# A change to a kernel

A Trainium2 kernel in raw Bass. Each change is traced through the code before it is run; then its result is given, and at the end why.

## The inputs

From the reference program:

~~~python
D_MODEL = 1024
BATCH = 1
SEQ = 256
DEPTH = 2
N_A_LAYERS = DEPTH // 2
N_B_LAYERS = DEPTH - N_A_LAYERS
MLSTM_HEADS = 4
MLSTM_INNER = 2 * D_MODEL
MLSTM_HEAD_DIM = MLSTM_INNER // MLSTM_HEADS
CONV_WIDTH = 4
MLSTM_CHUNK = 128
ATTN_HEADS = 16
ATTN_HEAD_DIM = D_MODEL // ATTN_HEADS
MOBA_BLOCK = 256
MOBA_TOPK = 3
MOBA_QCHUNK = 32
N_EXPERTS = 16
N_GROUPS = 4
EXPERTS_PER_GROUP = N_EXPERTS // N_GROUPS
MOE_TOPK = 2
D_FF_EXPERT = 512
MOE_ROW_BLOCK = 256
DEEPNORM_ALPHA = (2.0 * DEPTH) ** 0.25
DEEPNORM_BETA = (8.0 * DEPTH) ** -0.25
LN_EPS = 1e-5
N_MOD_PER_LAYER = 6
DEPTH_2 = 4
CHUNK = 64
N_MIXERS = 3
EPS = 1e-6
POOL_WINDOWS = (2, 4, 8, 16)
N_POOL_GROUPS = len(POOL_WINDOWS)
POOL_GROUP = D_MODEL // N_POOL_GROUPS
SB_HEAD_DIM = 64
SB_HEADS = D_MODEL // SB_HEAD_DIM
Q_BLOCK = 128
S5_GROUP = 16
S5_GROUPS = D_MODEL // S5_GROUP
S5_STATE = 64
S5_DT_MIN = 1e-3
S5_DT_MAX = 1e-1
MEM_LEN = 256
XA_HEADS = 4
XA_HEAD_DIM = D_MODEL // XA_HEADS
CONV_WIDTH_2 = 3
def setup_inputs(seed=0):
    out = dict(first_inputs(seed))
    for name, value in second_inputs(seed + 1).items():
        if name != "x":
            out[name + "_2"] = value
    return out
def setup_inputs(seed=0):
    import zlib
    import numpy as np
    out = dict(_drawn_inputs(seed))
    spreads = {}
    factors = {'a_gn_g': 8.0,
     'a_skip': 8.0,
     'pool_scale_2': 2.833,
     's5_a_re_2': 64.0,
     's5_a_im_2': 38.192,
     's5_log_dt_2': 38.888,
     's5_b_re_2': 53.048,
     's5_b_im_2': 53.584,
     's5_c_re_2': 54.856,
     's5_c_im_2': 53.768,
     'xa_norm_g_2': 8.0,
     'mem_norm_g_2': 8.0,
     'ffn_conv_b_2': 5.161,
     'final_norm_g_2': 7.629}
    for name, (base, spread) in spreads.items():
        noise = np.random.default_rng([zlib.crc32(name.encode()), seed]).standard_normal(out[name].shape)
        drawn = base * np.exp(spread * noise) if base else spread * noise
        out[name] = __import__('jax').numpy.asarray(drawn.astype(out[name].dtype))
    for name, factor in factors.items():
        out[name] = (out[name] * factor).astype(out[name].dtype)
    return out
~~~

## The kernel

This version passes the check below. Parts that the changes do not touch are left out, as marked.

~~~python
from contextlib import ExitStack
import numpy as np
import concourse.bass as bass
from concourse import mybir
F32 = mybir.dt.float32
F32R = mybir.dt.float32r
ALU = mybir.AluOpType
ACT = mybir.ActivationFunctionType
AX = mybir.AxisListType
P = 128
T = 256
TT = T // P
D = 1024
KD = D // P
# ... lines 15 to 17 left out
RMS_EPS = 1e-6
MH = 4
MI = 2 * D
MD = MI // MH
AH = 16
AD = D // AH
NE = 16
# ... lines 25 to 29 left out
SG = 64
SP = 64
SC = D // SG
NT5 = SG // 2
XH = 4
XD = D // XH
FF = ((8 * D // 3 + 127) // 128) * 128
# ... lines 37 to 43 stand in the diff
TWO_PI_LO = 2.0 * float(np.pi) - 6.28125
ROUND_MAGIC = 12582912.0
COLS = [("c", 8), ("b_ada", 112), ("a_conv_w", 64), ("a_conv_b", 16), ("a_gn_g", 16), ("a_skip", 16),
# ... lines 47 to 55 left out
CONST_AT = {}
NCONST = 0
for _name, _n in CONSTS:
    CONST_AT[_name] = NCONST
    NCONST += _n
def constants():
    out = np.zeros((P, NCONST), np.float32)
    i, j = np.arange(P)[:, None], np.arange(T)[None, :]
    def put(name, v):
        out[:, CONST_AT[name]:CONST_AT[name] + v.shape[1]] = v
# ... lines 66 to 76 left out
    put("prio16", np.broadcast_to(np.arange(16, 0, -1.0), (P, 16)))
    put("prio4", np.broadcast_to(np.arange(4, 0, -1.0), (P, 4)))
    return out
# ... lines 80 to 96 stand in the diff
            if isinstance(w, list):
                for x in w:
                    wait(x)
                return
            sem, value = w() if callable(w) else w
# ... lines 102 to 110 stand in the diff
            ins = emit(eng)
# ... lines 112 to 117 stand in the diff
    def __getitem__(self, key):
        return Split(self.hi[key], self.lo[key])
def build(nc, A, out, upto, plan=None):
    ctx = ExitStack()
    with ctx:
        def sb(name, shape):
            return ctx.enter_context(nc.sbuf_tensor(name, shape, F32))
        nsem = [0]
        def sem(name):
            nsem[0] += 1
            return ctx.enter_context(nc.semaphore(name))
        ring = [sb(f"ring{i}", [P, SLOT]) for i in range(NSLOT)]
        parts = [ctx.enter_context(nc.sbuf_tensor(f"parts{i}", [P, 2, SLOT], F32R)) for i in range(NSPLIT)]
        X = sb("X", [P, TT, D])
        CONST = sb("CONST", [P, NCONST])
        COL = sb("COL", [P, NCOLS])
        SHARED = sb("SHARED", [P, 4096])
        ROWG = sb("ROWG", [P, D])
# ... lines 136 to 141 left out
        STAT = sb("STAT", [P, 64])
        with nc.sbuf_tensor("ARENA_R", [P, NARENA], F32R) as ARENA_R:
            pass
        ARENA = sb("ARENA", [P, NARENA])
        RT = sb("RT", [P, D])
# ... lines 147 to 149 left out
        banks = [ctx.enter_context(nc.psum_tensor(f"bank{i}", [P, 512], F32)) for i in range(8)]
        PE = Queue(sem("pe_done"), False)
        DV = Queue(sem("vector_done"), True)
        AC = Queue(sem("scalar_done"), True)
        LD = Queue(sem("weights_queue"), False)
        ML = Queue(sem("misc_queue"), False)
        def const(name, n=None):
            a = CONST_AT[name]
            return CONST[:, a:a + (n or dict(CONSTS)[name])]
        def col(name, j=0, n=1):
            a = COL_AT[name] + j
            return COL[:, a:a + n]
# ... lines 162 to 169 left out
        def arena(*shape, at=None, whole=None):
            n = int(np.prod(shape))
            a = arena_at[0] if at is None else at
            if at is None:
                arena_at[0] += n
            assert arena_at[0] <= NARENA, arena_at[0]
            v = (ARENA if whole is None else whole)[:, a:a + n]
            if len(shape) == 2:
                v = v.rearrange("p (a b) -> p a b", a=shape[0])
            elif len(shape) == 3:
                v = v.rearrange("p (a b c) -> p a b c", a=shape[0], b=shape[1])
            return v
# ... lines 182 to 185 left out
        slot_sem = [sem(f"slot{i}") for i in range(NSLOT)]
        units = []
        raw_free, part_free, part_ready = {}, {}, {}
# ... lines 189 to 192 left out
        def split_unit(n):
            src, _ = plan[n]
            m = split_no[n] = len(split_no)
# ... lines 196 to 204 stand in the diff
            k = src.shape[1]
            dst = raw_view(n, src)
            freed = (lambda: raw_free[n - NSLOT]) if n >= NSLOT else None
            LD.add(lambda e: e.dma_start(dst.rearrange("p (k n) -> p k n", k=k), src)
                   .then_inc(slot_sem[n % NSLOT], 16), freed, signal=False)
# ... lines 210 to 214 left out
            if not split:
                return n, dst.rearrange("p (k n) -> p k n", k=k), (slot_sem[n % NSLOT], 16 * (n // NSLOT + 1))
# ... lines 217 to 228 left out
        def small(dst, src, *waits):
            s = sem(f"small{nsem[0]}")
            ML.add(lambda e: e.dma_start(dst, src).then_inc(s, 16), *waits, signal=False)
# ... lines 232 to 234 left out
        bank_free = [None] * 8
        turn = [0]
        def rot():
            turn[0] = (turn[0] + 1) % 4
            return 4 + turn[0]
        def mm(o, l, r, k, K, *waits, signal=False):
            if isinstance(l, Split):
                PE.add(lambda e: e.matmul(o, l.hi, r.hi, start=(k == 0), stop=False), *waits, signal=False)
                PE.add(lambda e: e.matmul(o, l.hi, r.lo, start=False, stop=False), signal=False)
                return PE.add(lambda e: e.matmul(o, l.lo, r.hi, start=False, stop=(k == K - 1)), signal=signal)
            return PE.add(lambda e: e.matmul(o, l, r, start=(k == 0), stop=(k == K - 1)), *waits, signal=signal)
        def transposes(b, pairs, *waits):
            for n, (at, src) in enumerate(pairs):
                m, w = src.shape[0], src.shape[1]
                o = banks[b][0:w, at:at + m]
                tok = PE.add(lambda e, o=o, src=src, m=m: e.transpose(o, src, ident[0:m, 0:m]),
                             *((list(waits) + [bank_free[b]]) if n == 0 else ()), signal=(n == len(pairs) - 1))
            return tok
        flip = [0]
        def affine(o, i, scale, bias, *waits, on=None):
# ... lines 255 to 257 left out
            if on == "A":
                return AC.add(lambda e: e.activation(o, i, ACT.Identity, bias=0.0 if bias is None else bias,
                                                     scale=scale), *waits)
# ... lines 261 to 263 left out
        def copy(o, i, *waits, on=None):
            if on is None:
                flip[0] ^= 1
                on = "AD"[flip[0]]
            if on == "A":
                return AC.add(lambda e: e.copy(o, i), *waits)
            return DV.add(lambda e: e.tensor_copy(o, i), *waits)
        def tt(o, a, b, op, *waits):
            return DV.add(lambda e: e.tensor_tensor(o, a, b, op), *waits)
        def ts(o, a, s1, s2, op0, op1=None, *waits):
            if s2 is None:
                return DV.add(lambda e: e.tensor_scalar(o, a, s1, None, op0), *waits)
            return DV.add(lambda e: e.tensor_scalar(o, a, s1, s2, op0, op1), *waits)
        def stt(o, a, s, b, op0, op1, *waits, acc=None):
            if acc is None:
                return DV.add(lambda e: e.scalar_tensor_tensor(o, a, s, b, op0, op1), *waits)
            return DV.add(lambda e: e.scalar_tensor_tensor(o, a, s, b, op0, op1, accum_out=acc), *waits)
        def act(o, i, f, *waits, bias=0.0, scale=1.0, acc=None):
            return AC.add(lambda e: e.activation(o, i, f, bias=bias, scale=scale, accum_out=acc), *waits)
        def bank2(b):
            return banks[b][:, :].rearrange("p (a t) -> p a t", a=2)
        def to_channels(w, src, nk, n_out, evac, ready, n0=0):
# ... lines 286 to 296 left out
        def to_tokens(w, src, nk, first, last, ready, k0=0):
            tok = None
            for t in range(TT):
                for h in range(2):
                    b = 2 * t + h
                    for k in range(nk):
                        fresh, end = first and k == 0, last and k == nk - 1
                        tok = mm(banks[b][:, :], src[:, k0 + k, t * P:(t + 1) * P], w[:, k, h * 512:(h + 1) * 512],
                                 0 if fresh else 1, 2 if end else 9,
                                 *([ready] + ([bank_free[b]] if fresh else []) if k == 0 else []),
                                 signal=(k == nk - 1))
                    acc_tok[b] = tok
            return tok
        def split_out(dst, src, scale, *waits):
            t = act(dst.hi, src, ACT.Identity, *waits, scale=scale)
            return stt(dst.lo, src, scale, dst.hi.bitcast(F32), ALU.mult, ALU.subtract, t, *waits)
        def stats(t, *waits):
            bn = STAT[:, 8 + 12 * t:20 + 12 * t].rearrange("p (a b) -> p a b", a=2)
            for h in range(2):
                DV.add(lambda e, h=h: e.bn_stats(bn[:, h, :], X[:, t, h * 512:(h + 1) * 512]), *waits)
            return DV.add(lambda e: e.bn_aggr(STAT[:, 2 * t:2 * t + 2],
                                              STAT[:, 8 + 12 * t:20 + 12 * t].rearrange("p (a b) -> p a b", a=2)))
        def inv_sqrt(o, v, eps, *waits):
            tok = ts(o, v, 1.0, eps, ALU.mult, ALU.add, *waits)
            tok = act(o, o, ACT.Sqrt, tok)
            return DV.add(lambda e: e.reciprocal(o, o), tok)
        def layer_norm(t, g_ready):
            tok = stats(t)
            inv_sqrt(STAT[:, 4 + t:5 + t], STAT[:, 2 * t + 1:2 * t + 2], LN_EPS, tok)
            ts(X[:, t, :], X[:, t, :], STAT[:, 2 * t:2 * t + 1], STAT[:, 4 + t:5 + t], ALU.subtract, ALU.mult)
# ... lines 327 to 344 stand in the diff
                for k in range(0, KD, 4):
                    b = rot()
                    tok = transposes(b, [(j * P, src[:, t, (k + j) * P:(k + j + 1) * P]) for j in range(4)],
# ... lines 348 to 410 left out
        def modulated(scale, shift, tmp, dst, also=None):
# ... lines 412 to 424 left out
        def mlstm():
# ... lines 426 to 486 left out
            E, S, ST = arena(3 * P), arena(3 * P), arena(3 * P)
            m, bn = arena(16), arena(TT * 6)
            for h in range(MH):
# ... lines 490 to 496 left out
                src = xc[:, 4 * h:4 * h + 4, :]
# ... lines 498 to 502 left out
                for t in range(TT):
                    b = rot()
                    for k in range(4):
                        tok = mm(banks[b][:, :], xm[:, 4 * h + k, 3 + t * P:3 + (t + 1) * P], wv[:, k, :], k, 4,
                                 arrived, bank_free[b], signal=(k == 3))
# ... lines 508 to 513 stand in the diff
                for n, (tq, tk) in enumerate(((0, 0), (1, 1), (1, 0))):
                    for k in range(4):
                        stok = mm(banks[bs][:, n * P:(n + 1) * P], q[:, k, tq * P:(tq + 1) * P],
# ... lines 517 to 568 left out
            z_free = [None, None]
            def evac_z(n, b, tok):
                i = (n // 2) % 2
                z = RT[:, 512 * i:512 * i + 512].rearrange("p (a t) -> p a t", a=2)
                t1 = act(z, bank2(b), ACT.Silu, tok, z_free[i])
# ... lines 574 to 579 left out
            for s in range(8):
                n, w, arrived = take(rows_of(A["a_w_out"], 2 * s, 2), split=False)
                give(n, to_tokens(w, xc, 2, s == 0, s == 7, [arrived, zr], k0=2 * s))
# ... lines 583 to 591 stand in the diff
            h_ready = [DV.last()]
            b = rot()
            for t in range(TT):
# ... lines 595 to 598 left out
            pr, sel, w1, w2, comb = (arena(TT, NE) for _ in range(5))
# ... lines 600 to 663 left out
            def down(e_):
                i = e_ % 2
                for s in range(2):
                    n, w, arrived = take(rows_of(A["moe_w_down"][layer, e_], 2 * s, 2))
                    hid_free[i] = to_tokens(w, HID[i], 2, e_ == 0 and s == 0, e_ == NE - 1 and s == 1,
                                            [arrived, down_ready[e_]], k0=2 * s)
                    give(n, hid_free[i])
            down_ready = {}
# ... lines 672 to 677 stand in the diff
            return residual(2 * layer + 1, A["ln_g"][layer, 1], A["ln_b"][layer, 1])
        def project_heads(dst, w, c0, scale, src, ready, on=None):
            toks = []
# ... lines 681 to 687 left out
        def project_values(dst, w, c0, src, ready):
            toks = []
# ... lines 690 to 702 left out
            return toks
        def out_product(w, src, ready):
            for s in range(4):
# ... lines 706 to 711 stand in the diff
                    s = slice(h * 512, (h + 1) * 512)
                    b = 2 * t + h
                    tok = tt(X[:, t, s], X[:, t, s], banks[b][:, :], ALU.add, acc_tok[b])
                    bank_free[b] = tok
# ... lines 716 to 723 stand in the diff
            o = arena2(KD, T, at=2 * KD * T)
            tmp = arena(KD, T, at=arena_at[0])
            h_ready = channels(X, modulated(7, 6, tmp, HT, also=(tmp, KVH, 13, 12)), x_done)
            h_ready = [DV.last(), AC.last()]
# ... lines 728 to 783 stand in the diff
            p0 = AD * (h % 2)
            o = banks[b][p0:p0 + AD, :]
            vh = [v_[:, s, h * AD:(h + 1) * AD] for s in range(TT)]
            mm(o[:, 0:P], vh[0], PT[:, 0:P], 0, 1, tok, bank_free[b])
            mm(o[:, P:T], vh[0], PT[:, P:T], 0, 2)
            return mm(o[:, P:T], vh[1], PT[:, T:3 * P], 1, 2, signal=True)
        def normed(gain, layer, x_done, dst):
            xn = arena(TT, D)
            row_ready = small(ROWG[:, :], row(A[gain][layer]), rowg_read[0])
            toks = rms(X, xn, row_ready, x_done)
# ... lines 794 to 800 left out
        def pool_mixer(layer, j, x_done):
# ... lines 802 to 820 left out
            for t in range(TT):
                for g in range(4):
                    b = 2 * t + g // 2
                    for k in range(2):
                        ready = mm(banks[b][:, (g % 2) * T:(g % 2 + 1) * T], pt[:, 2 * g + k, t * P:(t + 1) * P],
# ... lines 826 to 835 left out
        def stick_breaking(layer, x_done):
            fence()
            HT = arena2(KD, T)
            h_ready = normed("mix_norm_g_2", layer, x_done, HT)()
            q, k_, v_, o = arena(KD, T), arena(KD, T), arena(TT, D), arena2(KD, T)
            w = A["sb_w_qkv_2"][0]
# ... lines 842 to 899 stand in the diff
            fence()
            HT = arena(KD, T)
            h_ready = normed("mix_norm_g_2", layer, x_done, HT)()
# ... lines 903 to 906 left out
            br, bi, cr, ci = (arena(NT5, 2 * SC) for _ in range(4))
# ... lines 908 to 911 left out
            dt, x, th, r, cs, sn, er, em, sh, nr, ni, rd, cor, coi, u1, u2 = tm
# ... lines 913 to 943 left out
            tt(cor, cor, rd, ALU.mult)
            tt(coi, ni, are, ALU.mult)
# ... lines 946 to 964 stand in the diff
                    b = rot()
                    tok = transposes(b, [(j * P, src[:, 4 * (k + j):4 * (k + j) + 4, :].rearrange("p a b -> p (a b)"))
# ... lines 967 to 1024 stand in the diff
                    n, w, arrived = take(cols_of(A["s5_w_glu_2"][0], c0 + h * 256, 256), split=False)
                    for t in range(TT):
# ... lines 1027 to 1034 left out
                x_done = tt(X[:, :, s], X[:, :, s], rt, ALU.add)
            return [x_done, x_done]
        def cross(layer, x_done):
            fence()
            MG, HT = arena2(KD, T), arena2(KD, T)
# ... lines 1040 to 1044 left out
            q, k_, v_ = arena(KD, T), arena(KD, T), arena(TT, D)
            ready = project_heads(k_, A["xa_wkv_2"][layer], 0, 1.0, MG, m_ready)
            vready = project_values(v_, A["xa_wkv_2"][layer], D, MG, m_ready)
            h_ready = move()
# ... lines 1049 to 1051 left out
            E, ET = arena(XH, TT, T, at=4096), [arena(2, T, at=6144 + 512 * i) for i in range(2)]
            sm = arena(4 * XH, at=7168)
            s_tok, p_tok, et_free = {}, {}, [None, None]
            for h in range(XH):
                for t in range(TT):
# ... lines 1057 to 1082 stand in the diff
            return add_acc()
        def ffn(layer, x_done):
            fence()
            HT = arena2(KD, T)
            h_ready = normed("ffn_norm_g_2", layer, x_done, HT)()
# ... lines 1088 to 1090 left out
            U = [arena(2, 2 + T) for _ in range(4)]
            CV = [arena(2, T) for _ in range(2)]
            for u in U:
# ... lines 1094 to 1113 stand in the diff
                give(n, to_channels(wg, HT, KD, 2, evac(2 * i + 1, CV[i], KF + 2 * s, None), [arrived, h_ready]))
                t3 = act(CV[i], CV[i], ACT.Silu, u_free[2 * i + 1])
                n, wv, arrived = take(cols_of(w_up, s * 256, 256))
# ... lines 1117 to 1133 left out
        x_done = mlstm()
        steps = []
# ... lines 1136 to 1167 left out
        done = small(out.rearrange("(t p) n -> p t n", p=P), X[:, :, :], DV.last())
# ... lines 1169 to 1229 left out
    _, units = program(None)
    nc, _ = program(units)
# ... lines 1232 to 1234 left out
~~~

## The check

Each version is built for the chip and then run in the instruction-level simulator with its race detector on. The run must end, and the outputs must be finite and agree with the reference within bounds. A version can fail by a data race, a semaphore race, a deadlock, NaN or inf, wrong values, a read of memory that it has not written, or a refusal by the build. The simulator fills memory that was never written with NaN and refuses most reads of bytes that still belong to an earlier tile.

## Change 1, to the kernel above

~~~diff
--- before.py
+++ after.py
@@ -37,7 +37,7 @@
 KF = FF // P
 NSLOT = 5
 NSPLIT = 3
-NARENA = 16900
+NARENA = 17000
 SLOT = 2048
 NEG = 1e30
 TWO_PI_HI = 6.28125
@@ -80,17 +80,18 @@
 class Queue:
     def __init__(self, sem, chained):
         self.sem, self.chained, self.steps, self.count = sem, chained, [], 0
-    def add(self, emit, *waits, signal=True):
-        self.steps.append((waits, emit, signal))
+        self.lag = 0
+    def add(self, emit, *waits, signal=True, alone=False):
+        self.steps.append((waits, emit, signal, None if alone else self.lag))
         if signal:
             self.count += 1
         return (self.sem, self.count)
     def hold(self, *waits):
-        self.steps.append((waits, None, False))
+        self.steps.append((waits, None, False, None))
     def last(self):
         return (self.sem, self.count)
     def run(self, eng):
-        met, done = {}, 0
+        met, done, chain = {}, 0, []
         def wait(w):
             if w is None:
                 return
@@ -102,9 +103,9 @@
             if value > 0 and met.get(id(sem), 0) < value:
                 met[id(sem)] = value
                 eng.wait_ge(sem, value)
-        for waits, emit, signal in self.steps:
-            if self.chained:
-                wait((self.sem, done))
+        for waits, emit, signal, lag in self.steps:
+            if self.chained and lag is not None and len(chain) > lag:
+                wait((self.sem, chain[-1 - lag]))
             wait(list(waits))
             if emit is None:
                 continue
@@ -112,6 +113,8 @@
             if signal:
                 ins.then_inc(self.sem, 1)
                 done += 1
+                if lag is not None:
+                    chain.append(done)
 class Split:
     def __init__(self, hi, lo):
         self.hi, self.lo = hi, lo
@@ -196,9 +199,10 @@
             w, p = raw_view(n, src), parts[m % NSPLIT]
             size = w.shape[1]
             t = AC.add(lambda e: e.copy(p[:, 0, 0:size], w), (slot_sem[n % NSLOT], 16 * (n // NSLOT + 1)),
-                       part_free.get(m - NSPLIT))
+                       part_free.get(m - NSPLIT), alone=True)
             raw_free[n] = part_ready[n] = DV.add(
-                lambda e: e.tensor_tensor(p[:, 1, 0:size], w, p[:, 0, 0:size].bitcast(F32), ALU.subtract), t)
+                lambda e: e.tensor_tensor(p[:, 1, 0:size], w, p[:, 0, 0:size].bitcast(F32), ALU.subtract), t,
+                alone=True)
         def take(src, split=True):
             n = len(units)
             units.append((src, split))
@@ -327,18 +331,16 @@
             tt(X[:, t, :], X[:, t, :], ROWG[:, :], ALU.mult, *g_ready)
             return tt(X[:, t, :], X[:, t, :], ROWB[:, :], ALU.add)
         def rms(src, dst, gain, x_done):
-            toks = []
+            c = STAT[:, 32:34]
             for t in range(TT):
-                c = STAT[:, 32 + t:33 + t]
-                tok = act(RT[:, :], src[:, t, :], ACT.Square, x_done[t], DV.last(), acc=c)
-                tok = ts(c, c, 1.0 / D, RMS_EPS, ALU.mult, ALU.add, tok)
-                tok = act(c, c, ACT.Sqrt, tok)
-                DV.add(lambda e, c=c: e.reciprocal(c, c), tok)
-                if gain is None:
-                    toks.append(ts(dst[:, t, :], src[:, t, :], c, None, ALU.mult))
-                else:
-                    toks.append(stt(dst[:, t, :], src[:, t, :], c, ROWG[:, :], ALU.mult, ALU.mult, gain))
-            return toks
+                tok = act(RT[:, :], src[:, t, :], ACT.Square, x_done[t], acc=c[:, t:t + 1])
+            tok = ts(c, c, 1.0 / D, RMS_EPS, ALU.mult, ALU.add, tok)
+            tok = act(c, c, ACT.Sqrt, tok)
+            DV.add(lambda e: e.reciprocal(c, c), tok)
+            if gain is None:
+                return [ts(dst[:, t, :], src[:, t, :], c[:, t:t + 1], None, ALU.mult) for t in range(TT)]
+            return [stt(dst[:, t, :], src[:, t, :], c[:, t:t + 1], ROWG[:, :], ALU.mult, ALU.mult, gain)
+                    for t in range(TT)]
         def channels(src, move, x_done):
             toks = []
             for t in range(TT):
@@ -508,6 +510,8 @@
                     bank_free[b] = copy(v[:, t, :], banks[b][:, :], tok)
                     r["all"].append(bank_free[b])
                 give(n, tok)
+                if h < 3:
+                    ada(3 + h)
                 bg, bs = rot(), rot()
                 gtok = mm(banks[bg][:, 0:T], ident[0:MH, h:h + 1].broadcast_to([MH, P]), GR[0:MH, :], 0, 1,
                           bank_free[bg], signal=True)
@@ -583,9 +587,6 @@
             return residual(0, A["ln_g"][0, 0], A["ln_b"][0, 0])
         def moe(layer, x_done):
             v = 6 * layer + 3
-            ada(v)
-            ada(v + 1)
-            ada(v + 2)
             fence()
             H, HT = arena(KD, T), arena2(KD, T)
             h_ready = channels(X, modulated(v + 1, v, H, HT), x_done)
@@ -672,6 +673,8 @@
             for e_ in range(NE):
                 up(e_)
                 down_ready[e_] = hid_ready[e_ % 2]
+                if layer == 0 and 1 <= e_ <= 8:
+                    ada(5 + e_)
                 if e_:
                     down(e_ - 1)
             down(NE - 1)
@@ -706,6 +709,7 @@
                 n, v, arrived = take(rows_of(w, 2 * s, 2))
                 give(n, to_tokens(v, src, 2, s == 0, s == 3, [arrived, ready], k0=2 * s))
         def add_acc():
+            act(STAT[:, 40:41], STAT[:, 41:42], ACT.Sqrt)
             toks = []
             for t in range(TT):
                 for h in range(2):
@@ -716,8 +720,6 @@
                 toks.append(tok)
             return toks
         def moba(x_done):
-            for v in (6, 7, 8, 12, 13):
-                ada(v)
             fence()
             HT, KVH = arena2(KD, T), arena2(KD, T)
             q, k_, v_ = arena(KD, T), arena(KD, T), arena(TT, D)
@@ -728,56 +730,68 @@
             ready = project_heads(k_, A["b_w_kv"], 0, 1.0, KVH, h_ready)
             ready += project_values(v_, A["b_w_kv"], D, KVH, h_ready)
             ready += project_heads(q, A["b_wq"], 0, AD ** -0.5, HT, h_ready)
-            NB = 3
+            NB = 4
             DV.hold(PE.last())
             AC.hold(PE.last())
             E, ET = ([arena(3 * P, at=3 * P * (NB * j + i)) for i in range(NB)] for j in range(2))
             sm = arena(4 * NB, at=6 * NB * P)
-            e_free, et_free, s_tok, s_bank = [None] * NB, [None] * NB, {}, {}
-            def scores(h):
-                b = h % 4
-                p0 = AD * (h % 2)
-                qh, kh = q[p0:p0 + AD, h // 2, :], k_[p0:p0 + AD, h // 2, :]
-                mm(banks[b][:, 0:P], qh[:, 0:P], kh[:, 0:P], 0, 1, ready, bank_free[b])
-                s_tok[h] = mm(banks[b][:, P:3 * P], qh[:, P:T], kh[:, 0:T], 0, 1, signal=True)
-            def soft(h):
-                i, b = h % NB, h % 4
-                slope = 2.0 ** (-8.0 * (h + 1) / AH)
-                c = sm[:, 4 * i:4 * i + 4]
-                dist = CONST[:, CONST_AT["dist0"]:CONST_AT["dist0"] + 3 * P]
-                bank_free[b] = stt(E[i], dist, -slope, banks[b][:, 0:3 * P], ALU.mult, ALU.add, s_tok[h], e_free[i])
-                parts = (slice(0, P), slice(P, 3 * P))
-                for t, s in enumerate(parts):
-                    tok = DV.add(lambda e, t=t, s=s: e.tensor_reduce(c[:, t:t + 1], E[i][:, s], AX.X, ALU.max,
-                                                                     negate=True))
-                for t, s in enumerate(parts):
-                    t2 = act(E[i][:, s], E[i][:, s], ACT.Exp, tok, bias=c[:, t:t + 1], acc=c[:, 2 + t:3 + t])
-                DV.add(lambda e: e.reciprocal(c[:, 2:4], c[:, 2:4]), t2)
-                for t, s in enumerate(parts):
-                    tok = ts(E[i][:, s], E[i][:, s], c[:, 2 + t:3 + t], None, ALU.mult)
-                return tok
-            o_bank = {}
-            def values(h, p_tok):
-                i = h % NB
+            dist = CONST[:, CONST_AT["dist0"]:CONST_AT["dist0"] + 3 * P]
+            parts_ = (slice(0, P), slice(P, 3 * P))
+            e_free, et_free, s_tok, p_tok, et_tok = [None] * NB, [None] * NB, {}, {}, {}
+            def pair(g):
+                return (2 * g, 2 * g + 1)
+            def scores(g):
+                for h in pair(g):
+                    b, p0 = h % 4, AD * (h % 2)
+                    qh, kh = q[p0:p0 + AD, h // 2, :], k_[p0:p0 + AD, h // 2, :]
+                    mm(banks[b][:, 0:P], qh[:, 0:P], kh[:, 0:P], 0, 1, ready, bank_free[b])
+                    s_tok[h] = mm(banks[b][:, P:3 * P], qh[:, P:T], kh[:, 0:T], 0, 1, signal=True)
+            def soft(g):
+                DV.hold(DV.last())
+                AC.hold(AC.last())
+                DV.lag = AC.lag = 1
+                col_of = lambda h: sm[:, 4 * (h % NB):4 * (h % NB) + 4]
+                for h in pair(g):
+                    slope = 2.0 ** (-8.0 * (h + 1) / AH)
+                    bank_free[h % 4] = stt(E[h % NB], dist, -slope, banks[h % 4][:, 0:3 * P], ALU.mult, ALU.add,
+                                           s_tok[h], e_free[h % NB])
+                m_tok = {}
+                for t, s in enumerate(parts_):
+                    for h in pair(g):
+                        m_tok[h] = DV.add(lambda e, h=h, t=t, s=s: e.tensor_reduce(
+                            col_of(h)[:, t:t + 1], E[h % NB][:, s], AX.X, ALU.max, negate=True))
+                x_tok = {}
+                for t, s in enumerate(parts_):
+                    for h in pair(g):
+                        c = col_of(h)
+                        x_tok[h] = act(E[h % NB][:, s], E[h % NB][:, s], ACT.Exp, m_tok[h], bias=c[:, t:t + 1],
+                                       acc=c[:, 2 + t:3 + t])
+                for h in pair(g):
+                    DV.add(lambda e, h=h: e.reciprocal(col_of(h)[:, 2:4], col_of(h)[:, 2:4]), x_tok[h])
+                for t, s in enumerate(parts_):
+                    for h in pair(g):
+                        p_tok[h] = ts(E[h % NB][:, s], E[h % NB][:, s], col_of(h)[:, 2 + t:3 + t], None, ALU.mult)
+                DV.lag = AC.lag = 0
+            def turn_p(g):
+                for h in pair(g):
+                    i, b = h % NB, rot()
+                    e_free[i] = transposes(b, [(n * P, E[i][:, n * P:(n + 1) * P]) for n in range(3)], p_tok[h])
+                    bank_free[b] = et_tok[h] = copy(ET[i], banks[b][:, 0:3 * P], e_free[i], et_free[i], on="A")
+            def values(g):
                 b = rot()
-                e_free[i] = transposes(b, [(n * P, E[i][:, n * P:(n + 1) * P]) for n in range(3)], p_tok)
-                bank_free[b] = tok = copy(ET[i], banks[b][:, 0:3 * P], e_free[i], et_free[i], on="A")
-                if h % 2 == 0:
-                    o_bank[0] = rot()
-                b = o_bank[0]
-                et_free[i] = attend(b, h, v_, ET[i], tok)
-                if h % 2:
-                    bank_free[b] = split_out(o[:, h // 2, :], banks[b][:, 0:T], 1.0, et_free[i])
-            for h in range(3):
-                scores(h)
-            p_tok = {}
-            for h in range(AH):
-                p_tok[h] = soft(h)
-                if h + 3 < AH:
-                    scores(h + 3)
-                if h:
-                    values(h - 1, p_tok[h - 1])
-            values(AH - 1, p_tok[AH - 1])
+                for h in pair(g):
+                    et_free[h % NB] = attend(b, h, v_, ET[h % NB], et_tok[h])
+                bank_free[b] = split_out(o[:, g, :], banks[b][:, 0:T], 1.0, et_free[h % NB])
+            scores(0)
+            scores(1)
+            for g in range(AH // 2):
+                soft(g)
+                if g + 2 < AH // 2:
+                    scores(g + 2)
+                turn_p(g)
+                if g:
+                    values(g - 1)
+            values(AH // 2 - 1)
             out_product(A["b_wo"], o, DV.last())
             return residual(2, A["ln_g"][1, 0], A["ln_b"][1, 0])
         def attend(b, h, v_, PT, tok):
@@ -842,58 +856,74 @@
             ready = project_heads(q, w, 0, AD ** -0.5, HT, h_ready)
             ready += project_heads(k_, w, D, 1.0, HT, h_ready)
             ready += project_values(v_, w, 2 * D, HT, h_ready)
-            NB = 3
+            NB = 4
             DV.hold(PE.last())
             AC.hold(PE.last())
             SPL, MIN, LS, AT = ([arena(3 * P, at=3 * P * (NB * j + i)) for i in range(NB)] for j in range(4))
             past = CONST[:, CONST_AT["past0"]:CONST_AT["past0"] + 3 * P]
-            s_tok, r_tok, l_free, a_free = {}, {}, [None] * NB, [None] * NB
-            o_bank = {}
-            def scores(h):
-                b = h % 4
-                p0 = AD * (h % 2)
-                qh, kh = q[p0:p0 + AD, h // 2, :], k_[p0:p0 + AD, h // 2, :]
-                mm(banks[b][:, 0:T], kh[:, 0:P], qh, 0, 1, ready, bank_free[b])
-                s_tok[h] = mm(banks[b][:, T:3 * P], kh[:, P:T], qh[:, P:T], 0, 1, signal=True)
-            def logs(h):
-                i, b = h % NB, h % 4
-                z = banks[b][:, 0:3 * P]
-                act(SPL[i], z, ACT.Abs, s_tok[h], a_free[i])
-                tok = act(SPL[i], SPL[i], ACT.Exp, scale=-1.0)
-                t1 = act(SPL[i], SPL[i], ACT.Ln, bias=1.0)
-                stt(LS[i], z, 0.0, SPL[i], ALU.max, ALU.add, t1, l_free[i])
-                r_tok[h] = tt(LS[i], LS[i], past, ALU.mult)
-                bank_free[b] = stt(MIN[i], z, 0.0, SPL[i], ALU.min, ALU.subtract)
-            def finish_head(h):
-                i = h % NB
+            later, negone = const("later"), const("negone")
+            s_tok, r_tok, a_tok, l_free, a_free = {}, {}, {}, [None] * NB, [None] * NB
+            def pair(g):
+                return (2 * g, 2 * g + 1)
+            def scores(g):
+                for h in pair(g):
+                    b, p0 = h % 4, AD * (h % 2)
+                    qh, kh = q[p0:p0 + AD, h // 2, :], k_[p0:p0 + AD, h // 2, :]
+                    mm(banks[b][:, 0:T], kh[:, 0:P], qh, 0, 1, ready, bank_free[b])
+                    s_tok[h] = mm(banks[b][:, T:3 * P], kh[:, P:T], qh[:, P:T], 0, 1, signal=True)
+            def alternate(on):
+                if on:
+                    DV.hold(DV.last())
+                    AC.hold(AC.last())
+                DV.lag = AC.lag = int(on)
+            def logs(g):
+                alternate(True)
+                z = lambda h: banks[h % 4][:, 0:3 * P]
+                for h in pair(g):
+                    act(SPL[h % NB], z(h), ACT.Abs, s_tok[h])
+                for h in pair(g):
+                    act(SPL[h % NB], SPL[h % NB], ACT.Exp, scale=-1.0)
+                t1 = {h: act(SPL[h % NB], SPL[h % NB], ACT.Ln, bias=1.0) for h in pair(g)}
+                for h in pair(g):
+                    stt(LS[h % NB], z(h), 0.0, SPL[h % NB], ALU.max, ALU.add, t1[h], l_free[h % NB])
+                for h in pair(g):
+                    r_tok[h] = tt(LS[h % NB], LS[h % NB], past, ALU.mult)
+                for h in pair(g):
+                    bank_free[h % 4] = stt(MIN[h % NB], z(h), 0.0, SPL[h % NB], ALU.min, ALU.subtract)
+                alternate(False)
+            def weights(g):
+                alternate(True)
+                t1, t2 = {}, {}
+                for h in pair(g):
+                    i, b = h % NB, rot()
+                    mm(banks[b][:, 0:P], later, LS[i][:, 0:P], 0, 1, r_tok[h], bank_free[b])
+                    mm(banks[b][:, P:T], later, LS[i][:, P:T], 0, 2)
+                    mm(banks[b][:, P:T], negone, LS[i][:, T:3 * P], 1, 2)
+                    l_free[i] = mm(banks[b][:, T:3 * P], later, LS[i][:, T:3 * P], 0, 1, signal=True)
+                    t1[h] = bank_free[b] = tt(AT[i], MIN[i], banks[b][:, 0:3 * P], ALU.add, l_free[i], a_free[i])
+                for h in pair(g):
+                    t2[h] = act(AT[h % NB], AT[h % NB], ACT.Exp, t1[h])
+                for h in pair(g):
+                    a_tok[h] = tt(AT[h % NB], AT[h % NB], past, ALU.mult, t2[h])
+                alternate(False)
+            def values(g):
                 b = rot()
-                later, negone = const("later"), const("negone")
-                mm(banks[b][:, 0:P], later, LS[i][:, 0:P], 0, 1, r_tok[h], bank_free[b])
-                mm(banks[b][:, P:T], later, LS[i][:, P:T], 0, 2)
-                mm(banks[b][:, P:T], negone, LS[i][:, T:3 * P], 1, 2)
-                l_free[i] = mm(banks[b][:, T:3 * P], later, LS[i][:, T:3 * P], 0, 1, signal=True)
-                t1 = tt(AT[i], MIN[i], banks[b][:, 0:3 * P], ALU.add, l_free[i], a_free[i])
-                bank_free[b] = t1
-                t2 = act(AT[i], AT[i], ACT.Exp, t1)
-                t3 = tt(AT[i], AT[i], past, ALU.mult, t2)
-                if h % 2 == 0:
-                    o_bank[0] = rot()
-                b = o_bank[0]
-                return b, t3
-            def put(h, b, tok):
-                i = h % NB
-                a_free[i] = attend(b, h, v_, AT[i], tok)
-                if h % 2:
-                    bank_free[b] = split_out(o[:, h // 2, :], banks[b][:, 0:T], 1.0, a_free[i])
-            for h in range(3):
-                scores(h)
-            for h in range(AH):
-                logs(h)
-                if h + 3 < AH:
-                    scores(h + 3)
-                if h:
-                    put(h - 1, *finish_head(h - 1))
-            put(AH - 1, *finish_head(AH - 1))
+                for h in pair(g):
+                    a_free[h % NB] = attend(b, h, v_, AT[h % NB], a_tok[h])
+                bank_free[b] = split_out(o[:, g, :], banks[b][:, 0:T], 1.0, a_free[h % NB])
+            scores(0)
+            scores(1)
+            for g in range(AH // 2):
+                logs(g)
+                if g + 2 < AH // 2:
+                    scores(g + 2)
+                if g:
+                    weights(g - 1)
+                if g > 1:
+                    values(g - 2)
+            weights(AH // 2 - 1)
+            values(AH // 2 - 2)
+            values(AH // 2 - 1)
             out_product(A["sb_w_o_2"][0], o, DV.last())
             return add_acc()
         def s5(layer, x_done):
@@ -946,19 +976,42 @@
             tt(u1, nr, aim, ALU.mult)
             tt(coi, coi, u1, ALU.subtract)
             tt(coi, coi, rd, ALU.mult)
-            G8 = 4
-            CT, ST_ = arena(G8, T), arena(G8, T)
-            W1, W2 = arena(8, P), arena(8, P)
+            G5 = 4
+            ncr = arena(NT5, 2 * SC)
+            tables = [(arena(G5, T), arena(G5, T)) for _ in range(2)]
+            W1, W2 = arena(G5, P), arena(G5, P)
+            V = [arena(4, T) for _ in range(2)]
             wide = lambda v: v.unsqueeze(2).broadcast_to([P, NT5, 2 * SC])
-            b1 = W1.rearrange("p a b -> p (a b)").rearrange("p (a b) -> p a b", a=NT5)
-            b2 = W2.rearrange("p a b -> p (a b)").rearrange("p (a b) -> p a b", a=NT5)
+            b1, b2 = (v.rearrange("p a b -> p (a b)").rearrange("p (a b) -> p a b", a=NT5) for v in V)
             tt(b1, br, wide(coi), ALU.mult)
             tt(b2, bi, wide(coi), ALU.mult)
             tt(br, br, wide(cor), ALU.mult)
             tt(br, br, b2, ALU.subtract)
             tt(bi, bi, wide(cor), ALU.mult)
             tt(bi, bi, b1, ALU.add)
+            ts(ncr, cr, -1.0, None, ALU.mult)
             bar_ready = ts(ci, ci, -1.0, None, ALU.mult)
+            t_ready, t_free = {}, {}
+            def make_table(g):
+                C, S = tables[g % 2]
+                i = g * G5
+                pool = lambda f, *w: ML.add(f, ML.last() if ML.count else None, *w)
+                gt = lambda o, a, b, op, *w: pool(lambda e: e.tensor_tensor(o, a, b, op), *w)
+                pool(lambda e: e.tensor_copy(C[:, :, 0:1], cs[:, i:i + G5].unsqueeze(2)), bar_ready, t_free.get(g - 2))
+                pool(lambda e: e.tensor_copy(S[:, :, 0:1], sn[:, i:i + G5].unsqueeze(2)))
+                n = 1
+                while n < T:
+                    cn = C[:, :, n - 1:n].broadcast_to([P, G5, n])
+                    sn_ = S[:, :, n - 1:n].broadcast_to([P, G5, n])
+                    lo, hi = slice(0, n), slice(n, 2 * n)
+                    gt(W1[:, :, lo], S[:, :, lo], sn_, ALU.mult)
+                    gt(W2[:, :, lo], S[:, :, lo], cn, ALU.mult)
+                    gt(S[:, :, hi], C[:, :, lo], sn_, ALU.mult)
+                    gt(C[:, :, hi], C[:, :, lo], cn, ALU.mult)
+                    gt(C[:, :, hi], C[:, :, hi], W1[:, :, lo], ALU.subtract)
+                    t_ready[g] = gt(S[:, :, hi], S[:, :, hi], W2[:, :, lo], ALU.add)
+                    n *= 2
+            make_table(0)
             BT = [arena(KD, P) for _ in range(2)]
             for src, dst in ((br, BT[0]), (bi, BT[1])):
                 for k in range(0, KD, 4):
@@ -967,58 +1020,69 @@
                                          for j in range(4)], bar_ready)
                     bank_free[b] = bt_ready = copy(dst[:, k:k + 4, :], banks[b][:, :].rearrange(
                         "p (a b) -> p a b", a=4), tok, on="D")
-            V = arena(4, T)
-            Z = [arena(2, T) for _ in range(2)]
-            z_free = [None, None]
-            DV.hold(h_ready)
-            yb = None
-            for i in range(NT5):
-                if i % G8 == 0:
-                    c8, s8 = cs[:, i:i + G8].unsqueeze(2), sn[:, i:i + G8].unsqueeze(2)
-                    DV.add(lambda e, c8=c8: e.tensor_copy(CT[:, :, 0:1], c8))
-                    DV.add(lambda e, s8=s8: e.tensor_copy(ST_[:, :, 0:1], s8))
-                    n = 1
-                    while n < T:
-                        cn = CT[:, :, n - 1:n].broadcast_to([P, G8, n])
-                        sn_ = ST_[:, :, n - 1:n].broadcast_to([P, G8, n])
-                        lo, hi = slice(0, n), slice(n, 2 * n)
-                        tt(W1[:, 0:G8, lo], ST_[:, :, lo], sn_, ALU.mult)
-                        tt(W2[:, 0:G8, lo], ST_[:, :, lo], cn, ALU.mult)
-                        tt(ST_[:, :, hi], CT[:, :, lo], sn_, ALU.mult)
-                        tt(CT[:, :, hi], CT[:, :, lo], cn, ALU.mult)
-                        tt(CT[:, :, hi], CT[:, :, hi], W1[:, 0:G8, lo], ALU.subtract)
-                        tt(ST_[:, :, hi], ST_[:, :, hi], W2[:, 0:G8, lo], ALU.add)
-                        n *= 2
-                ct, st = CT[:, i % G8, :], ST_[:, i % G8, :]
+            flat = lambda v: v.rearrange("p a b -> p (a b)").rearrange("p (a b) -> p a b", a=4)
+            PR = [flat(br), flat(bi)]
+            pr_free, p_tok, u_tok, u_bank = [bt_ready, bt_ready], {}, {}, {}
+            two = lambda v: v.unsqueeze(1).broadcast_to([P, 2, T])
+            def inputs_of(i):
                 kt, p0 = i // 4, 32 * (i % 4)
-                b = rot()
+                b = u_bank[i] = rot()
                 for j in range(2):
-                    tok = mm(bank2(b)[:, j, :], BT[j][p0:p0 + 32, kt, :], HT[p0:p0 + 32, kt, :], 0, 1,
-                             bt_ready, bank_free[b], signal=(j == 1))
-                bu = bank2(b)
-                two = lambda v: v.unsqueeze(1).broadcast_to([P, 2, T])
-                tt(V[:, 0:2, :], bu, two(ct), ALU.mult, tok)
-                bank_free[b] = tt(V[:, 2:4, :], bu, two(st), ALU.mult)
-                tt(V[:, 0, :], V[:, 0, :], V[:, 3, :], ALU.add)
-                tt(V[:, 1, :], V[:, 1, :], V[:, 2, :], ALU.subtract)
+                    u_tok[i] = mm(bank2(b)[:, j, :], BT[j][p0:p0 + 32, kt, :], HT[p0:p0 + 32, kt, :], 0, 1,
+                                  bt_ready, bank_free[b], signal=(j == 1))
+            def recur(i):
+                both = (i, i + 1)
+                g = i // G5
+                ct, st = ([tables[g % 2][m][:, x % G5, :] for x in both] for m in range(2))
+                DV.hold(DV.last())
+                DV.lag = 1
+                for n, x in enumerate(both):
+                    tt(V[n][:, 0:2, :], bank2(u_bank[x]), two(ct[n]), ALU.mult, u_tok[x], t_ready[g])
+                for n, x in enumerate(both):
+                    bank_free[u_bank[x]] = tt(V[n][:, 2:4, :], bank2(u_bank[x]), two(st[n]), ALU.mult)
+                for n in range(2):
+                    tt(V[n][:, 0, :], V[n][:, 0, :], V[n][:, 3, :], ALU.add)
+                for n in range(2):
+                    tt(V[n][:, 1, :], V[n][:, 1, :], V[n][:, 2, :], ALU.subtract)
                 for j in range(2):
-                    DV.add(lambda e, j=j, i=i: e.tensor_tensor_scan(
-                        V[:, 2 + j, :], er[:, i:i + 1].broadcast_to([P, T]), V[:, j, :], 0.0, ALU.mult, ALU.add))
-                z = Z[i % 2]
-                tt(z, V[:, 2:4, :], two(ct), ALU.mult, z_free[i % 2])
-                tt(V[:, 0:2, :], V[:, 2:4, :], two(st), ALU.mult)
-                tt(z[:, 0, :], z[:, 0, :], V[:, 1, :], ALU.subtract)
-                ztok = tt(z[:, 1, :], z[:, 1, :], V[:, 0, :], ALU.add)
-                if i % 4 == 0:
-                    yb = (i // 4) % 2
+                    for n, x in enumerate(both):
+                        tok = DV.add(lambda e, j=j, n=n, x=x: e.tensor_tensor_scan(
+                            V[n][:, 2 + j, :], er[:, x:x + 1].broadcast_to([P, T]), V[n][:, j, :], 0.0,
+                            ALU.mult, ALU.add), v_free[n])
+                for n, x in enumerate(both):
+                    p_tok[x] = [tt(PR[n][:, 0:2, :], V[n][:, 2:4, :], two(ct[n]), ALU.mult, pr_free[n])]
+                DV.lag = 0
+                for n, x in enumerate(both):
+                    v_free[n] = ML.add(lambda e, n=n: e.tensor_tensor(PR[n][:, 2:4, :], V[n][:, 2:4, :], two(st[n]),
+                                                                      ALU.mult), tok, pr_free[n])
+                    p_tok[x].append(v_free[n])
+                t_free[g] = [v_free[1], p_tok[i + 1][0]]
+            v_free = [None, None]
+            def outputs_of(i):
+                kt, p0, yb = i // 4, 32 * (i % 4), (i // 4) % 2
                 o = banks[yb][p0:p0 + 32, 0:T]
-                mm(o, cr[:, i, :], z[:, 0, :], 0, 2, ztok, bank_free[yb])
-                z_free[i % 2] = mm(o, ci[:, i, :], z[:, 1, :], 1, 2, signal=True)
+                pr = PR[i % 2]
+                mm(o, cr[:, i, :], pr[:, 0, :], 0, 4, p_tok[i], bank_free[yb])
+                mm(o, ci[:, i, :], pr[:, 1, :], 1, 4)
+                mm(o, ci[:, i, :], pr[:, 2, :], 2, 4)
+                pr_free[i % 2] = mm(o, ncr[:, i, :], pr[:, 3, :], 3, 4, signal=True)
                 if i % 4 == 3:
                     g = MEMG[:, kt, :]
                     bank_free[yb] = stt(g, HT[:, kt, :], col("s5_d_2", kt), banks[yb][:, 0:T], ALU.mult, ALU.add,
-                                        z_free[i % 2])
-                    gtok = act(g, g, ACT.Gelu_apprx_tanh, bank_free[yb])
+                                        pr_free[i % 2])
+                    return act(g, g, ACT.Gelu_apprx_tanh, bank_free[yb])
+            DV.hold(h_ready)
+            inputs_of(0)
+            inputs_of(1)
+            for i in range(0, NT5, 2):
+                if i % G5 == 0 and i // G5 + 1 < NT5 // G5:
+                    make_table(i // G5 + 1)
+                recur(i)
+                if i + 2 < NT5:
+                    inputs_of(i + 2)
+                    inputs_of(i + 3)
+                outputs_of(i)
+                gtok = outputs_of(i + 1)
             for h in range(4):
                 bs = [rot(), rot()]
                 for m, c0 in enumerate((0, D)):
@@ -1057,26 +1121,34 @@
                     for c in range(2):
                         s_tok[h] = mm(banks[h][:, t * T:(t + 1) * T], q[:, 2 * h + c, t * P:(t + 1) * P],
                                       k_[:, 2 * h + c, :], c, 2, ready, bank_free[h], signal=(c == 1))
+            m_tok = {}
+            cs = [sm[:, 4 * h:4 * h + 4] for h in range(XH)]
             for h in range(XH):
-                c = sm[:, 4 * h:4 * h + 4]
-                tok = DV.add(lambda e, h=h, c=c: e.tensor_reduce(c[:, 0:2], bank2(h), AX.X, ALU.max, negate=True),
-                             s_tok[h])
+                m_tok[h] = DV.add(lambda e, h=h: e.tensor_reduce(cs[h][:, 0:2], bank2(h), AX.X, ALU.max,
+                                                                 negate=True), s_tok[h])
+            for h in range(XH):
                 for t in range(TT):
-                    t2 = act(E[:, h, t, :], bank2(h)[:, t, :], ACT.Exp, tok, bias=c[:, t:t + 1],
-                             acc=c[:, 2 + t:3 + t])
+                    t2 = act(E[:, h, t, :], bank2(h)[:, t, :], ACT.Exp, m_tok[h], bias=cs[h][:, t:t + 1],
+                             acc=cs[h][:, 2 + t:3 + t])
                 bank_free[h] = t2
-                DV.add(lambda e, c=c: e.reciprocal(c[:, 2:4], c[:, 2:4]), t2)
-                p_tok[h] = tt(E[:, h, :, :], E[:, h, :, :], c[:, 2:4].unsqueeze(2).broadcast_to([P, TT, T]), ALU.mult)
-            for h in range(XH):
+                DV.add(lambda e, h=h: e.reciprocal(cs[h][:, 2:4], cs[h][:, 2:4]), t2)
+                p_tok[h] = tt(E[:, h, :, :], E[:, h, :, :], cs[h][:, 2:4].unsqueeze(2).broadcast_to([P, TT, T]),
+                              ALU.mult)
+            et_tok = {}
+            def turn_p(h):
                 b = rot()
                 tok = transposes(b, [((m * 2 + t) * P, E[:, h, t, m * P:(m + 1) * P])
                                      for m in range(2) for t in range(TT)], p_tok[h])
-                bank_free[b] = tok = copy(ET[h % 2], bank2(b), tok, et_free[h % 2], on="A")
+                bank_free[b] = et_tok[h] = copy(ET[h % 2], bank2(b), tok, et_free[h % 2], on="A")
+            turn_p(0)
+            for h in range(XH):
+                if h + 1 < XH:
+                    turn_p(h + 1)
                 b = rot()
                 for d in range(2):
                     for m in range(2):
                         t2 = mm(bank2(b)[:, d, :], v_[:, m, h * XD + d * P:h * XD + (d + 1) * P], ET[h % 2][:, m, :],
-                                m, 2, tok, vready, bank_free[b], signal=(m == 1))
+                                m, 2, et_tok[h], vready, bank_free[b], signal=(m == 1))
                 et_free[h % 2] = t2
                 bank_free[b] = split_out(o[:, 2 * h:2 * h + 2, :], bank2(b), 1.0, t2)
             out_product(A["xa_wo_2"][layer], o, DV.last())
@@ -1094,20 +1166,24 @@
                 DV.add(lambda e, u=u: e.memset(u[:, :, 0:2], 0.0))
             w_up, w_dn = A["ffn_w_up_2"][layer], A["ffn_w_down_2"][layer]
             u_free, cv_free, hid_tok = [None] * 4, [None] * 2, {}
-            def conv(dst, u, c, *waits):
-                w = lambda j: col("ffn_conv_w_2", (layer * 3 + j) * 2 * KF + c)
-                ts(dst, u[:, 2:2 + T], w(2), col("ffn_conv_b_2", layer * 2 * KF + c), ALU.mult, ALU.add, *waits)
-                stt(dst, u[:, 1:1 + T], w(1), dst, ALU.mult, ALU.add)
-                return stt(dst, u[:, 0:T], w(0), dst, ALU.mult, ALU.add)
+            def conv(dst, u, c0, *waits):
+                w = lambda j, n: col("ffn_conv_w_2", (layer * 3 + j) * 2 * KF + c0 + n)
+                DV.lag = 1
+                for n in range(2):
+                    ts(dst[:, n, :], u[:, n, 2:2 + T], w(2, n), col("ffn_conv_b_2", layer * 2 * KF + c0 + n),
+                       ALU.mult, ALU.add, *waits)
+                for j in (1, 0):
+                    for n in range(2):
+                        tok = stt(dst[:, n, :], u[:, n, j:j + T], w(j, n), dst[:, n, :], ALU.mult, ALU.add)
+                DV.lag = 0
+                return tok
             def up(s):
                 i, turn_ = s % 2, (s // 2) % 3
                 hid = hids[turn_][:, 2 * i:2 * i + 2, :]
                 def evac(u, dst, c0, cv):
                     def f(_, b, tok):
                         t1 = copy(U[u][:, :, 2:2 + T], bank2(b), tok, u_free[u], on="A")
-                        for j in range(2):
-                            t2 = conv(dst[:, j, :], U[u][:, j, :], c0 + j, t1, cv)
-                        u_free[u] = t2
+                        u_free[u] = conv(dst, U[u], c0, t1, cv)
                         return t1
                     return f
                 n, wg, arrived = take(cols_of(w_up, FF + s * 256, 256))
~~~

### Trace

**1. Hunks in order.**
- `NARENA` 16900 to 17000: SBUF, +400 bytes a partition.
- `Queue`: `lag`, `alone`, list `chain`; same semaphores.
- `split_unit`: AC copy and DV subtract leave the chain; `parts`, ring slots.
- `rms`: one pass over `STAT[:, 32:34]`; `DV.last()` goes from the Square.
- `mlstm`, `moe`, `moba`: `ada` calls move.
- `add_acc`: a Sqrt from `STAT[:, 41:42]` to `STAT[:, 40:41]`.
- `moba`: heads in pairs, NB = 4; banks 0-3 scores, 4-7 rotating.
- `stick_breaking`: the same, four arrays of four buffers.
- `s5`: tables on ML, two `V`, `PR` over `br`/`bi`, `ncr`, last product on ML.
- `cross`: reductions first, transposes one head ahead. `ffn`: `conv` interleaves two channels at lag 1.

**2. Queue.** With lag 0, `wait((self.sem, chain[-1]))` waits for the last unexempted instruction. With lag 1, `chain[-2]` leaves exactly one neighbour outstanding. Counts stay cumulative through `done`. A token from an exempt step is still `self.count`, which matches the increments. The numbering closes.

**3. Exempt split steps.** AC waits for the slot load and `part_free.get(m - NSPLIT)`. DV waits `t` before reading `p[:, 0]`, which carries both earlier conditions with it. A slot reload waits `raw_free`. Closed by those tokens.

**4. rms.** Could the second Square's accumulator write meet an older DV read of `c`? Within one call, `ts` waits for the second Square, then the Sqrt and reciprocal follow by tokens and the DV chain. Across the calls from `normed`, `x_done[t]` holds AC. In `cross` the lines around `normed` are left out. The question stays open.

**5. add_acc.** Who writes `STAT[:, 41:42]`? Printed uses reach columns 0-7, 8-31 and 32-33. A memset may be in omitted lines, so no verdict rests here. The result in column 40 has no printed reader.

**6. moba pair g = 0.** DV order is stt0, stt1, red0, red1, red0, red1. At lag 1 the first red0 waits for stt0. Exp waits `m_tok[h]`, the second reduction of that head. Reciprocal waits `x_tok[h]`; ts0 waits for recip0 through `chain[-2]`. Head 4 reuses E[0], and its stt waits `e_free[0]` from `turn_p(0)`. scores(2) uses banks 0 and 1 after `bank_free` from soft(0). The last trip, g = 7, has no further scores, then values(7). E and ET cover 2·4·384 = 3072 words and `sm` 16 more, reaching 3088, inside the 4096-word HT area that 2·KD·T implies. Closed by `DV.hold(PE.last())` and the AC hold.

**7. stick_breaking.** Four groups of 4·384 words reach 6144. Where q begins depends on the omitted arena bookkeeping after `xn`; if HT (4096) and xn (2048) stay allocated, q begins at exactly 6144. At lag 1 Abs0, Abs1, Exp0 is ordered by `chain[-2]`. `SPL` of pair g is rewritten at g+2. The Abs no longer waits `a_free`, but its last reader is the MIN stt, whose token frees the score bank. scores(g+2) waits that bank, and Abs waits `s_tok`. MIN is rewritten on DV after the older AT addition in the held chain. These close.

**8. s5 space and table.** Printed parts: HT 2048, four arrays 4096, ncr 1024, tables 4096, W1/W2 1024, V 2048, BT 2048, in all 16384. Scratch `tm` adds perhaps 16·32 = 512. Whether xn still counts is decided in omitted lines, so the total cannot be formed. The table widths run n = 1, 2, ..., 128, ending at column 255, and W1 needs 128 columns: in bounds. Operands are SBUF, legal for GPSIMD if ML runs there; that assignment is omitted. Each `pool` step waits `ML.last()`, which meets the warning that consecutive Pool instructions are no barrier. make_table(2), called at i = 4, waits `t_free[0]`, set by recur(2). Closed.

**9. PR over br and bi.** `flat(br)` is 4 by 256 = 1024 words. The first writes wait `bt_ready`, the last DV copy after both sets of transposes. Rewrites wait `pr_free[n]`. The four products give cr·zr and ci·zi with the signs restored through `ncr`: PR[2] is V2·st, multiplied by ci, and PR[3] is V3·st, multiplied by ncr. That matches the old z0 = V2·ct − V3·st and z1 = V3·ct + V2·st. Closed.

**10. V across trips.** recur(0) ends with ML reading V:
`ML.add(... PR[n][:, 2:4, :], V[n][:, 2:4, :], two(st[n]) ...)`, token `v_free[n]`.
recur(2) writes the same bytes on DV:
`tt(V[n][:, 2:4, :], bank2(u_bank[x]), two(st[n]), ALU.mult)`.
That call carries no wait. `v_free[n]` is attached only to the scans, two stages later. Could something earlier on DV cover it?
- `DV.hold(DV.last())` covers DV only.
- The first pair waits `u_tok[2]`, `u_tok[3]`. Their matmuls come from inputs_of(2) and inputs_of(3), which PE runs before outputs_of(0), waiting only `bt_ready` and rotating banks freed by DV.
- `t_ready[0]` comes from make_table(0), ahead of the ML product.
- `pr_free` in recur(0) is the initial `bt_ready`; recur(2) waits the new `pr_free` only at its PR products, after the write.

So no path runs from `v_free[0]` of recur(0) to the DV write of V[0][:, 2:4] in recur(2).

**11. Other trips.** After i = 2, outputs_of(3) puts an stt on DV that waits `pr_free[1]`, whose matmuls waited `p_tok[3]` with `v_free[1]`. That orders recur(4). For i = 4 the outputs are 4 and 5, with no DV step, so recur(6) is open again, and so on to recur(30): eight unordered pairs of trips. In time, ML starts after the last scan, while DV has only two PR products and two V[0:2] products before the write. GPSIMD is the slower engine for two-input work (the Trainium skill's GPSIMD reference, about 2.6 cycles an element), so real overlap is likely for n = 1 especially.

**12. Remaining places.** `cross`: turn_p(h+1) writes ET[(h+1)%2] after `et_free`, set by head h−1. `ffn`: conv at lag 1 alternates two halves, so each stt's `dst` predecessor is `chain[-2]`; the first ts waits t1, and `u_free` takes the last token. Both close. The moved `ada` calls rest on an omitted body.

**13. Weighing.** The V overwrite in step 10 is unordered on every build and needs no hidden line. The STAT read and the rms reuse are only possible faults; the STAT read, if real, would come as an unwritten read. The forecast is a data race between the ML product reading V[n][:, 2:4] and the next DV product writing it.

Verdict before the run: it fails with a data race (chance of passing: 7 in 100).

### Result

The version failed with a data race.

~~~text
RaceCondition: Single-core race (core 0)
READ(ARENA) without proper synchronization with prior op WRITE(ARENA) which is DVE instruction #1738, but this READ is only synchronized with DVE instructions through #1733.
Prior Instruction I-26136 : DVE TensorTensor wait:S[vector_done]>=1736 out=[dt.float32@ARENA_set+13408:[[17000, 128], [1, 512]]] in=[dt.float32@bank5_set:[[512, 128], [1, 512]], dt.float32@ARENA_set+9312:[[17000, 128], [0, 2], [1, 256]]] op=AluOpType.mult  update:S[vector_done]++1
Current Instruction I-1345 :  PL TensorTensor wait:S[vector_done]>=1733 out=[dt.float32@ARENA_set+2656:[[17000, 128], [1, 512]]] in=[dt.float32@ARENA_set+13408:[[17000, 128], [1, 512]], dt.float32@ARENA_set+8800:[[17000, 128], [0, 2], [1, 256]]] op=AluOpType.mult  update:S[misc_queue]++1
~~~

## Trying a fix

Step 10 found this. The PL instruction is the ML product of recur(0), reading V[0][:, 2:4] at 13408 after vector_done 1733; DVE #1738, waiting only for 1736, is recur(2)'s product on those bytes. That first overwrite needs v_free[n], which only the later scans carry.

~~~diff
--- before.py
+++ after.py
@@ -1040,5 +1040,5 @@
                     tt(V[n][:, 0:2, :], bank2(u_bank[x]), two(ct[n]), ALU.mult, u_tok[x], t_ready[g])
                 for n, x in enumerate(both):
-                    bank_free[u_bank[x]] = tt(V[n][:, 2:4, :], bank2(u_bank[x]), two(st[n]), ALU.mult)
+                    bank_free[u_bank[x]] = tt(V[n][:, 2:4, :], bank2(u_bank[x]), two(st[n]), ALU.mult, v_free[n])
                 for n in range(2):
                     tt(V[n][:, 0, :], V[n][:, 0, :], V[n][:, 3, :], ALU.add)
~~~

Each overwrite of V[n][:, 2:4] now waits for the ML product of the previous trip, and None serves the first trip. That product waits for older scans and PR readers, so no cycle forms; make_table(1) before it needs only bar_ready. Counts and space stay unchanged. The remaining risk is a hidden second fault, chiefly the STAT reuse in rms or the buffer area of stick_breaking, both resting on left-out lines. Chance of passing: 77 in 100.

The patched version passed the check.

The run confirms the cause and the patch, in the simulator only (the patched version was not run on a chip).

The patch cures the fault for both values of `n`. It gives up the overlap of the overwrite with the ML read; the adds and subtracts that follow it in the DV queue now come after that read too. The scans' own `v_free[n]` is now redundant and may go: `met` already drops that second wait.

"which only the later scans carry" is too narrow: `p_tok[x]` and `t_free[g]` carry it too. Among the DV steps of `recur` it holds.

The two remaining risks were guesses at left-out lines; neither showed.

## Why change 1 failed

The code and the message give the rule: an overwrite on one engine must be ordered after the last reader on another, for instance by that reader's token or by a chain of waits that starts from it. Before the change, the chained DV queue ordered each overwrite behind all readers of V.

A chip could be harmed too. The Trainium skill's architecture page says engines run in parallel and synchronise only through semaphores, so the Pool product could read the next trip's values (not run on a chip).

The trace in hindsight. The forecast was right. Step 10 decided it; step 11's four products before the write hold, and its engine for ML is confirmed by "PL".

Step 5: "columns 0-7" is false; the printed uses are 0-5, besides 8-31 and 32-33.

Step 10: "two stages later" is false; after the write come the add, the subtract, then the scan, so three.

Step 8 left the total open and guessed 512 words of scratch. The printed offsets put V[0] at 12896, so V and BT end at 16992, under 17000, with 96 words more than the trace's 16896.

The patched version keeps the STAT read of step 5 and the `rms` reuse of step 4, and neither stopped it in the simulator. Steps 6 and 7 leaned on omitted arena bookkeeping.

To carry over. When the last reader of a reused buffer moves to another engine, put its token on the first instruction of the next trip that overwrites those bytes, unless an earlier wait already orders that instruction after the read; a wait on a later writer of the same bytes leaves the first overwrite open.
